# A change to a kernel

A Trainium2 kernel in raw Bass. Each change is traced through the code before it is run; then its result is given, and at the end why.

## The inputs

From the reference program:

~~~python
D_MODEL = 1024
BATCH = 1
SEQ = 512
DEPTH = 2
N_MIXERS = 2
N_NSA_LAYERS = (DEPTH + 1) // 2
N_HGRN_LAYERS = DEPTH // 2
NSA_HEADS = 16
NSA_KV_GROUPS = 4
NSA_GROUP_SIZE = NSA_HEADS // NSA_KV_GROUPS
NSA_HEAD_DIM = D_MODEL // NSA_HEADS
NSA_Q_DIM = NSA_HEADS * NSA_HEAD_DIM
NSA_KV_DIM = NSA_KV_GROUPS * NSA_HEAD_DIM
NSA_IN_DIM = NSA_Q_DIM + 6 * NSA_KV_DIM + 3 * NSA_HEADS
CMP_BLOCK = 32
CMP_STRIDE = 16
SEL_BLOCK = 64
N_SELECT = 8
WINDOW = 512
Q_BLOCK = 32
FORCED_SCORE = 1.0e4
REL_BUCKETS = 32
REL_MAX_DISTANCE = 1024
HGRN_EXPAND = 128
HGRN_HEADS = D_MODEL // HGRN_EXPAND
HGRN_KEY_DIM = HGRN_EXPAND
HGRN_VALUE_DIM = D_MODEL // HGRN_HEADS
HGRN_F_DIM = HGRN_HEADS * HGRN_KEY_DIM
HGRN_IN_DIM = 2 * HGRN_F_DIM + 2 * D_MODEL
HGRN_CHUNK = 32
MOE_GROUPS = 4
MOE_EXPERTS_PER_GROUP = 4
MOE_EXPERTS = MOE_GROUPS * MOE_EXPERTS_PER_GROUP
MOE_TOP_K = 2
MOE_FF = 512
MOE_ROW_BLOCK = 128
NORM_EPS = 1e-6
HEAD_DIM = 64
D_FF = 2752
A_HEADS = 6
A_WIDTH = 384
def setup_inputs(seed=0):
    out = dict(first_inputs(seed))
    for name, value in second_inputs(seed + 1).items():
        if name != "x":
            out[name + "_2"] = value
    return out
def setup_inputs(seed=0):
    import zlib
    import numpy as np
    out = dict(_drawn_inputs(seed))
    spreads = {}
    factors = {'norm_g': 3.33,
     'nsa_q_gain': 8.0,
     'nsa_k_gain': 8.0,
     'nsa_cmp_pe': 6.578,
     'hgrn_lower_bounds': 7.655,
     'hgrn_out_gain': 6.9,
     'ffn1_norm_2': 3.292,
     'rwkv_a0_2': 2.866,
     'rwkv_k_k_2': 8.0,
     'rwkv_k_a_2': 4.81,
     'rwkv_ln_w_2': 5.805,
     'rwkv_ln_b_2': 8.0,
     'rwkv_vres_mu_2': 44.427,
     'rwkv_v0_2': 67.989,
     'dsa_kv_norm_2': 8.0,
     'ffn2_norm_2': 4.671,
     'final_norm_2': 22.117}
    for name, (base, spread) in spreads.items():
        noise = np.random.default_rng([zlib.crc32(name.encode()), seed]).standard_normal(out[name].shape)
        drawn = base * np.exp(spread * noise) if base else spread * noise
        out[name] = jnp.asarray(drawn.astype(out[name].dtype))
    for name, factor in factors.items():
        out[name] = (out[name] * factor).astype(out[name].dtype)
    return out
~~~

## The kernel

This version passes the check below. Parts that the changes do not touch are left out, as marked.

~~~python
from contextlib import ExitStack
from itertools import chain
import numpy as np
import concourse.bass as bass
from concourse import mybir
ALU = mybir.AluOpType
ACT = mybir.ActivationFunctionType
F32 = mybir.dt.float32
F32R = mybir.dt.float32r
I32 = mybir.dt.int32
AX = mybir.AxisListType.X
NEG = -1.0e30
# ... lines 13 to 15 left out
SLOT = 4096
ARENA = 26240
# ... lines 18 to 23 stand in the diff
         ("vmu", 1), ("w0", 6), ("a0", 6), ("lora", 768), ("kk", 6), ("ka", 6), ("rk", 6), ("lnw", 6),
# ... lines 25 to 49 left out
    def mark(self, *key):
        self.n += self.step
        if key:
            self.table[key] = self.n
        return self.sem, self.step
    def also(self, *key):
        self.table[key] = self.n
    def at(self, *key):
        return self.sem, self.table[key] if self.final else 0
# ... lines 59 to 61 left out
    def wait_ge(self, sem, value):
        if value > self.known.get(id(sem), 0):
            self.known[id(sem)] = value
            self.e.wait_ge(sem, value)
    def chain(self):
        self.wait_ge(self.sem, self.n)
class Count:
    def op(self, *args, **kw):
        return self
    then_inc = wait_ge = dma_start = indirect_dma_start = matmul = transpose = activation = op
# ... lines 72 to 81 left out
    def take(self, key, *ends):
        i = self.n % len(self.bufs)
        self.n += 1
        self.place[key], self.before_it[key], self.ends[i] = i, self.ends[i], ends
        return self.bufs[i]
    def buf(self, key):
        return self.bufs[self.place.get(key, 0)]
    def before(self, key):
        return [signal.at(*event) for signal, *event in self.before_it[key]]
# ... lines 91 to 93 left out
def by_halves(x):
    return x.rearrange("p (a b) -> p b a", a=2)
def by_pairs(x):
    return x.rearrange("p (b a) -> p a b", a=2)
def in_halves(x):
    return x.rearrange("p (a b) -> p a b", a=2)
# ... lines 100 to 110 left out
def build(nc, T, out):
    ctx = ExitStack()
    with ctx:
# ... lines 114 to 117 left out
        def both(name, n):
            with nc.sbuf_tensor(name, [128, n], F32) as a:
                pass
            return a, sb(name + "_r", [128, n], F32R)
        slot_bufs = [sb(f"slot{i}", [128, SLOT])[:, :] for i in range(NSLOT)]
        xT = sb("xT", [128, 8, 512])
        hflat, hflat_r = both("hT", 4096)
        hT, hTr = (x[:, :].rearrange("p (k t) -> p k t", k=8) for x in (hflat, hflat_r))
# ... lines 126 to 129 left out
        modv = sb("modv", [128, 4, 24])
# ... lines 131 to 133 left out
        which = sb("which", [128, 32])[:, 0:6]
        arena, arena_r = both("arena", ARENA)
        psum = [ctx.enter_context(nc.psum_tensor(f"ps{i}", [128, 512], F32)) for i in range(8)]
# ... lines 137 to 143 stand in the diff
        consts_in, x_in, inputs_in = (Signal(sem(n), 16) for n in ("consts_in", "x_in", "inputs_in"))
# ... lines 145 to 149 left out
        rows_out = [Signal(sem(f"rows_out{i}"), 16) for i in range(2)]
        combined = [Signal(sem(f"combined{i}"), 16) for i in range(8)]
# ... lines 152 to 167 left out
            def take(self, key, *ends):
                return all_banks.take((self.stage, key), *ends)
            def buf(self, key):
                return all_banks.buf((self.stage, key))
            def before(self, key):
                return all_banks.before((self.stage, key))
# ... lines 174 to 183 left out
            def r(self, *shape):
                self.at += -self.at % 64
                return self.f(*shape, of=arena_r)
            def f(self, *shape, of=arena):
                n = int(np.prod(shape))
                assert self.at + n <= self.end, (self.at, n, self.end)
                ap = of[:, self.at:self.at + n]
                self.at += n
                if len(shape) == 2:
                    ap = ap.rearrange("p (a b) -> p a b", a=shape[0])
                if len(shape) == 3:
                    ap = ap.rearrange("p (a b c) -> p a b c", a=shape[0], b=shape[1])
                return ap
# ... lines 197 to 199 left out
        def cn(name):
            o, w = COFF[name]
            return const[:, o:o + w]
        ident, ones, blk = cn("ident"), cn("ones"), cn("blk")
# ... lines 204 to 262 left out
        def lin3_pe(p, c, ps, pieces, name, count, rh, rl, end, kt=8, ready=None, first=0, stacked=False):
# ... lines 264 to 305 left out
        def tok3_pe(p, c, ps, pieces, name, width, rh, rl, end, ready=None):
# ... lines 307 to 324 left out
        def busy_pe(p, bank, count):
            for _ in range(count):
                p.matmul(bank, ident, const[:, 0:bank.shape[-1]], start=True, stop=True, skip_group_check=True)
# ... lines 328 to 339 left out
        def rms_act(a, name, ps, m, dst, bias=None, split=False):
# ... lines 341 to 476 left out
        early, late = adas[0:4], adas[4:]
# ... lines 478 to 533 left out
        ar = Arena()
        Rb = ar.f(16, 512)
        pre.slices = [(arena[:, 4096 + i * SLOT:4096 + (i + 1) * SLOT], weights_in[NSLOT + i]) for i in range(4)]
        ar = Arena(20480)
        pre.sq, pre.rs, pre.tmp = [ar.f(512), ar.f(512)], ar.f(512), [ar.f(512), ar.f(512)]
# ... lines 539 to 541 left out
        pre.ps = Banks("pre")
# ... lines 543 to 637 left out
        ar = Arena()
        ar.at = 8192
        nsa.hl = Arena().r(8, 512)
        nsa.q = ar.f(8, 512)
        nsa.ks, nsa.kw = ar.f(2, 512), ar.f(2, 512)
# ... lines 643 to 648 left out
        mark = ar.at
# ... lines 650 to 654 left out
        nsa.ps = Banks("nsa")
# ... lines 656 to 851 left out
        ar.at = mark
        att = Stage("att")
        att.scores = ring([ar.f(2, 512) for _ in range(4)])
        att.turned = ring([ar.f(2, 512) for _ in range(3)])
# ... lines 856 to 858 left out
        att.ps = banks(0, 1, 2, 3, 4, 5)
        att.ada = banks(6)
        att.out = banks(7)
        att.lo = arena_r[:, 8192:12288].rearrange("p (k t) -> p k t", k=8)
# ... lines 863 to 981 left out
        def att_dve(v, cuts):
# ... lines 983 to 1022 left out
            def scale(u):
# ... lines 1024 to 1106 left out
        def res_dve(v, m, gate, moe):
            edge(dve, m.name)
            route_early_dve(v, moe)
            for i in range(8):
# ... lines 1111 to 1116 left out
                v.scalar_tensor_tensor(out=in_halves(xT[:, i, :]), in0=by_pairs(m.ps.buf((m.name, "out", i))),
                                       scalar=gate[:, i:i + 1],
                                       in1=in_halves(xT[:, i, :]), op0=ALU.mult, op1=ALU.add).then_inc(*dve.mark(m.name, "out", i))
        def moe_plan(l, resid):
# ... lines 1121 to 1127 left out
            m.first, m.second = banks(3), banks(4)
# ... lines 1129 to 1131 left out
            m.ext = [ar.f(SLOT) for _ in range(4)]
            m.rows = by4(m.ext[2])
            m.lg = ar.f(4, 20)
            m.root, m.rs, m.warm = ar.f(4), ar.f(4), ar.f(1)
# ... lines 1136 to 1142 stand in the diff
            m.row_end = lambda t4, hf: (act if t4 else dve).at(m.name, "row", t4, hf)
# ... lines 1144 to 1152 left out
            m.Lt = arena_r[:, ar.at:ar.at + 1024].rearrange("p (a b) -> p a b", a=8)
            assert ar.at + 1024 <= 5 * 4096
            m.xg = [ar.f(1024) for _ in range(2)]
            m.xh, m.xl = ([hflat_r[:, o:o + 1024] for o in (h, 2048 + h)] for h in (0, 1024))
            m.gsb = [ar.f(512) for _ in range(2)]
            m.spare = arena[:, ar.at:ar.at + 512]
# ... lines 1159 to 1164 stand in the diff
            m.steps = [[(t - 1, part, j) for part in range(2) for j in range(4) if 0 <= t - 1 < NB]
# ... lines 1166 to 1168 left out
            m.w = ring(list(zip(slot_bufs + m.ext[0:3], weights_in)))
            m.ps = Banks(m.name)
            m.yd = yrow[l]
            m.l = l
            return m
        def moe_sp(s, m):
# ... lines 1175 to 1200 left out
            for eng in (pe, act, dve):
                sp.wait_ge(*eng.at(n, "cuts used"))
# ... lines 1203 to 1260 left out
        def moe_pe(p, m):
# ... lines 1262 to 1303 left out
            pe.wait_ge(*dve.at(n, "first block"))
# ... lines 1305 to 1339 left out
            def up(b):
                xh, xl = m.xh[b % 2], m.xl[b % 2]
                for side, end in ((0, (act, n, "silu", b)), (1, (dve, n, "gated", b))):
# ... lines 1343 to 1345 left out
                    for j in range(4):
# ... lines 1347 to 1351 left out
                        for u in range(2):
                            k, cs = 2 * j + u, slice(u * 512, u * 512 + 512)
                            ks = slice(k * 128, k * 128 + 128)
                            p.matmul(bank, xh[:, ks], by_halves(hi[:, cs]), start=k == 0, stop=False, skip_group_check=True)
                            p.matmul(bank, xl[:, ks], by_halves(hi[:, cs]), start=False, stop=False, skip_group_check=True)
                            t = p.matmul(bank, xh[:, ks], by_halves(lo[:, cs]), start=False, stop=k == 7, skip_group_check=True)
# ... lines 1358 to 1364 stand in the diff
                pe.wait_ge(*dve.at(n, "a lo", b))
                for k in range(4):
# ... lines 1367 to 1370 left out
                    ks = slice(k * 128, k * 128 + 128)
                    for hf in range(2):
                        cs = slice(hf * 512, hf * 512 + 512)
                        p.matmul(bank[hf], ah[:, ks], by_halves(hi[:, cs]), start=k == 0, stop=False, skip_group_check=True)
                        p.matmul(bank[hf], al[:, ks], by_halves(hi[:, cs]), start=False, stop=False, skip_group_check=True)
# ... lines 1376 to 1385 stand in the diff
                    up(t - 1)
                if t == 1:
# ... lines 1388 to 1407 stand in the diff
            n = m.name
# ... lines 1409 to 1412 left out
        def route_tile_act(a, m, k):
            n = m.name
            act.wait_ge(*m.resid(k))
            a.activation(m.h[:, k, :], xT[:, k, :], ACT.Identity, scale=Acol[:, m.j, k:k + 1]).then_inc(*act.mark(n, "h", k))
            if k > 1:
                act.wait_ge(*pool.at(n, "sum", k - 2))
            a.activation(m.sq[k % 2], xT[:, k, :], ACT.Square).then_inc(*act.mark(n, "sq", k))
# ... lines 1420 to 1431 left out
        def moe_act(a, m, norm=None, cuts=None):
# ... lines 1433 to 1442 left out
            act.wait_ge(*pe.at(n, "cuts used"))
# ... lines 1444 to 1446 left out
            act.wait_ge(*dve.at(n, "second less first"))
            a.activation(m.w2, m.d, ACT.Exp).then_inc(*act.mark(n, "second exp"))
            act.wait_ge(*dve.at(n, "factor"))
            for t4 in range(1, 4):
                for hf in range(2):
                    act.wait_ge(*pe.at(n, "row", t4, hf))
                    a.activation(m.rows[:, t4, hf * 512:hf * 512 + 512], m.rps.buf((t4, hf)), ACT.Copy,
                                 scale=m.rs[:, t4:t4 + 1]).then_inc(*act.mark(n, "row", t4, hf))
            def turned(b, hf):
                return ps.buf(("x", b, hf)) if b else (m.first if hf else m.second).buf(("x", hf))
            def x_hi(b):
                if b > 1:
                    act.wait_ge(*pe.at(n, "used", b - 2, 1, 3))
# ... lines 1460 to 1468 left out
            def silu(b):
                if b > 1:
                    act.wait_ge(*pe.at(n, "a turned", b - 2))
                act.wait_ge(*pe.at(n, "used", b, 0, 3))
                a.activation(m.gsb[b % 2], ps.buf(("up", b, 0)), ACT.Silu).then_inc(*act.mark(n, "silu", b))
            def y(b):
                act.wait_ge(*pe.at(n, "y", b))
                if b > 1:
                    act.wait_ge(*rows_out[b % 2].at(n, b - 2))
                for hf in range(2):
                    a.activation(m.ysb[b % 2][:, hf * 512:hf * 512 + 512], ps.buf(("y", b, hf)), ACT.Copy) \
                        .then_inc(*act.mark(n, "y", b, hf))
# ... lines 1481 to 1486 stand in the diff
                for i in range(len(m.steps[t])):
# ... lines 1488 to 1498 stand in the diff
                    if i == 9 and t == NB:
# ... lines 1500 to 1516 stand in the diff
                for dt in range(8):
                    norm_act(a, norm, dt)
        def route_early_dve(v, m):
            n = m.name
            shift = modv[:, m.j, 0:8]
            v.tensor_tensor(m.shifts, m.router, shift.unsqueeze(2).to_broadcast([128, 8, 20]), ALU.mult).then_inc(*dve.mark())
            v.tensor_tensor(m.diag, ident.unsqueeze(1).to_broadcast([128, 8, 128]),
                            shift.unsqueeze(2).to_broadcast([128, 8, 128]), ALU.mult).then_inc(*dve.mark(n, "shift diagonal"))
        def moe_dve(v, m, norm=None, cuts=None):
# ... lines 1526 to 1529 left out
            def tt(o, x, y, op, *key):
                dve.chain()
                v.tensor_tensor(o, x, y, op).then_inc(*dve.mark(*key))
            def ts(o, x, s1, s2, op0, op1, *key):
# ... lines 1534 to 1538 left out
            def stt(o, x, s1, y, op0, op1, *key):
                dve.chain()
                v.scalar_tensor_tensor(out=o, in0=x, scalar=s1, in1=y, op0=op0, op1=op1).then_inc(*dve.mark(*key))
# ... lines 1542 to 1583 left out
            for hf in range(2):
                hs = slice(hf * 512, hf * 512 + 512)
                dve.wait_ge(*act.at(n, "shift row", hf))
                dve.wait_ge(*pe.at(n, "row", 0, hf))
                v.scalar_tensor_tensor(out=m.rows[:, 0, hs], in0=m.rps.buf((0, hf)), scalar=m.rs[:, 0:1],
                                       in1=m.shift_row[:, hs], op0=ALU.mult, op1=ALU.add).then_inc(*dve.mark(n, "row", 0, hf))
            bank = m.second.buf("ranks")
            dve.wait_ge(*pe.at(n, "ranks"))
            rank, iota = bank[:, 0:64].rearrange("p (a e) -> p a e", a=4), cn("iota")
# ... lines 1593 to 1599 left out
            v.tensor_tensor_scan(m.end, ones[:, 0:16], m.nb, 0.0, ALU.mult, ALU.add).then_inc(*dve.mark())
# ... lines 1601 to 1615 left out
            for jj in range(2):
                tt(m.Rt[:, 4 * jj:4 * jj + 4, :], m.Rt[:, 4 * jj:4 * jj + 4, :].bitcast(F32),
                   cn("tid").unsqueeze(2).to_broadcast([128, 4, NB + 1]), ALU.mult)
            tt(m.Lt, iota.unsqueeze(1).to_broadcast([128, 8, 128]), m.lo.unsqueeze(2).to_broadcast([128, 8, 128]), ALU.is_equal,
# ... lines 1620 to 1623 left out
            tt(m.cmpb, iota[:, 0:nx].unsqueeze(2).to_broadcast([128, nx, 16]), m.end.unsqueeze(1).to_broadcast([128, nx, 16]),
               ALU.is_ge)
            reduce(m.ebf, m.cmpb, ALU.add)
# ... lines 1627 to 1632 stand in the diff
                reduce(m.sg, m.ex, ALU.add)
                invert(m.sg)
                dve.wait_ge(*act.at(n, "second exp"))
                ts(m.d, m.w2, 1.0, None, ALU.add, None)
                invert(m.d)
                tt(m.w1, m.d, m.sg, ALU.mult)
                tt(m.w2, m.w2, m.w1, ALU.mult, n, "mix weights")
            def turned(b, hf):
                return ps.buf(("x", b, hf)) if b else (m.first if hf else m.second).buf(("x", hf))
            def x_lo(b):
                for hf in range(2):
                    hs = slice(hf * 512, hf * 512 + 512)
                    dve.wait_ge(*act.at(n, "x hi", b, hf))
                    v.tensor_tensor(m.xl[b % 2][:, hs], turned(b, hf), m.xh[b % 2][:, hs].bitcast(F32),
                                    ALU.subtract).then_inc(*dve.mark(n, "x lo", b, hf))
# ... lines 1648 to 1651 left out
            def gated(b):
                dve.wait_ge(*act.at(n, "silu", b))
                dve.wait_ge(*pe.at(n, "used", b, 1, 3))
                v.tensor_tensor(m.gsb[b % 2], m.gsb[b % 2], ps.buf(("up", b, 1)), ALU.mult) \
                    .then_inc(*dve.mark(n, "gated", b))
            for t in range(NB + 2):
# ... lines 1658 to 1661 left out
                for i in range(len(m.steps[t])):
# ... lines 1663 to 1671 left out
                    if i == 7 and t == 1:
# ... lines 1673 to 1705 stand in the diff
        def moe_pool(g, m):
# ... lines 1707 to 1709 left out
            for b in range(1, NB):
                if b > 2:
                    pool.wait_ge(*pe.at(n, "x turned", b - 2, 1))
# ... lines 1713 to 1727 stand in the diff
        ar = Arena()
# ... lines 1729 to 1732 left out
        ar = Arena(4 * 4096)
        hg.R0, hg.rows = ar.f(2, 8, 128), ar.f(2, 8, 128)
        hg.spans = Arena(5 * 4096).r(1024)
        ar = Arena(5 * 4096 + 1024)
        hg.places = ar.f(320)
        hg.after, hg.diag1 = hg.places[:, 0:128], hg.places[:, 288:320]
# ... lines 1739 to 1743 left out
        ar = Arena(ARENA - 4096)
        hg.hi, hg.kx = [ar.r(4, 128) for _ in range(2)], [ar.f(512) for _ in range(2)]
        hg.AT, hg.ke, hg.sq, hg.St = ar.f(512), ar.f(384), ar.f(512), [ar.f(128) for _ in range(3)]
        hg.X = [hflat[:, i * 2048:i * 2048 + 2048] for i in range(2)]
        hg.cuts = Cuts("hgrn", [rows_job(T["hgrn"][i], 512) for i in range(4)]
                       + [tiles_job(T["hgrn"][4 + i]) for i in range(4)])
        hg.ps = Banks("hgrn")
# ... lines 1751 to 1771 left out
        def hg_sums_pe(p, m):
# ... lines 1773 to 1784 stand in the diff
            pe.wait_ge(*act.at("hgrn", "x rows"))
            for t4 in range(4):
# ... lines 1787 to 1808 stand in the diff
            v.tensor_tensor(hg.lb, sm("hl0"), sm("hl1"), ALU.max).then_inc(*dve.mark())
            dve.chain()
            v.tensor_tensor(hg.t1, sm("hl0"), hg.lb, ALU.subtract).then_inc(*dve.mark())
            v.tensor_tensor(hg.t2, sm("hl1"), hg.lb, ALU.subtract).then_inc(*dve.mark("hgrn", "bound less top"))
# ... lines 1813 to 1820 left out
            v.tensor_tensor(hg.oml, hg.t1, hg.oml, ALU.mult).then_inc(*dve.mark("hgrn", "bounds"))
        def hg_proj_pe(p):
# ... lines 1823 to 1829 left out
            p.matmul(bank, ones, m.gsb[0], start=True, stop=True, skip_group_check=True).then_inc(*pe.mark("hgrn", "factor"))
# ... lines 1831 to 1836 left out
            for b in range(2):
                for hf in range(2):
# ... lines 1839 to 1842 left out
                    for h in range(4):
                        t = p.matmul(bank[:, h * 128:h * 128 + 128], hg.R0[:, b, 4 * hf + h, :], ident, start=True, stop=True,
# ... lines 1845 to 1850 left out
            lin3_pe(p, hg.cuts, hg.ps, pieces, ("hgrn", "proj"), 16, hTr, hg.hl, lambda i: (act, "hgrn", "proj", i))
# ... lines 1852 to 1858 stand in the diff
                .then_inc(*act.mark("hgrn", "root"))
            for k in range(8):
                act.wait_ge(*dve.at("hgrn", "whole", k))
                a.activation(hTr[:, k, :], hg_tmp(k), ACT.Identity,
                             bias=modv[:, 2, k:k + 1]).then_inc(*act.mark("hgrn", "x hi", k))
# ... lines 1864 to 1867 left out
            for s_ in range(4):
                hs = slice(4 * (s_ % 2), 4 * (s_ % 2) + 4)
# ... lines 1870 to 1880 left out
                for t4 in range(4):
                    if s_ < 2:
                        bank = by4(hg.ps.buf(("hgrn", "f", s_, t4)))
                        act.wait_ge(*pe.at("hgrn", "f", s_))
                        a.activation(chunk_of(hg.L, hs, t4), bank, ACT.Sigmoid).then_inc(*act.mark())
# ... lines 1886 to 1898 left out
                if s_ > 1:
                    act.wait_ge(*dve.at("hgrn", "f", s_ - 2))
                    a.activation(hg.L[:, hs, :], hg.L[:, hs, :], ACT.Ln).then_inc(*act.mark("hgrn", "log", s_ - 2))
# ... lines 1902 to 1910 left out
        def hg_proj_dve(v):
# ... lines 1912 to 1916 left out
            v.tensor_tensor(by4(m.gsb[0]), ident.unsqueeze(1).to_broadcast([128, 4, 128]),
                            hg.rs.unsqueeze(2).to_broadcast([128, 4, 128]), ALU.mult).then_inc(*dve.mark("hgrn", "factor diagonal"))
# ... lines 1919 to 1933 left out
            for s_ in range(4):
                hs = slice(4 * (s_ % 2), 4 * (s_ % 2) + 4)
                for i in range((1, 3, 0, 0)[s_], 8):
                    cut_lo(v, c, 8 * s_ + i + 3)
                if s_ < 2:
                    for t4 in range(4):
# ... lines 1940 to 1944 left out
                        v.tensor_tensor(x, x, hg.rows[:, 1, hs, :], ALU.mult).then_inc(*dve.mark())
                        v.tensor_tensor(k, k, hg.rows[:, 1, hs, :], ALU.mult).then_inc(*dve.mark())
                        dve.chain()
                        v.tensor_tensor(x, x, hg.rows[:, 0, hs, :], ALU.add).then_inc(*dve.mark("hgrn", "f", s_))
# ... lines 1949 to 1953 left out
                        v.tensor_copy(hg.v[:, hs, t4, :], by4(hg.ps.buf(("hgrn", "v", s_ - 2, t4)))) \
# ... lines 1955 to 1959 left out
        def hg_scan_pe(p):
# ... lines 1961 to 2089 left out
            for s, (t, half) in enumerate(hg.parts):
# ... lines 2091 to 2107 left out
                for k in range(4 * half, 4 * half + 4):
                    ks = slice(k % 4 * 128, k % 4 * 128 + 128)
# ... lines 2110 to 2123 left out
        def hg_scan_act(a):
# ... lines 2125 to 2170 left out
            def roots(g):
                hs = slice(16 * g, 16 * g + 16)
# ... lines 2173 to 2183 left out
            def y_hi(h):
                act.wait_ge(*dve.at("hgrn", "y", h))
                a.activation(hg.Lr[:, h, :], hg.q[:, h, :], ACT.Copy).then_inc(*act.mark("hgrn", "y hi", h))
# ... lines 2187 to 2235 left out
        def hg_scan_dve(v):
# ... lines 2237 to 2276 left out
                v.tensor_copy(hg.St[0], bank[:, 0:128]).then_inc(*dve.mark("hgrn", "S", h, 0))
# ... lines 2278 to 2285 left out
                v.tensor_copy(hg.ss[:, 4 * h:4 * h + 4], hg.misc.buf(("sums", h))[:, 0:4]).then_inc(*dve.mark("hgrn", "sums", h))
            def factors(g):
                hs = slice(16 * g, 16 * g + 16)
                dve.wait_ge(*act.at("hgrn", "roots", g))
                v.reciprocal(hg.ss[:, hs], hg.ss[:, hs]).then_inc(*dve.mark("hgrn", "factors", g))
            def y(h):
                dve.wait_ge(*pool.at("hgrn", "gated", h))
                dve.wait_ge(*pe.at("hgrn", "spread", h))
                v.scalar_tensor_tensor(out=hg.q[:, h, :], in0=hg.q[:, h, :], scalar=sm("out_gain"),
                                       in1=hg.misc.buf(("spread", h)), op0=ALU.mult, op1=ALU.mult) \
                    .then_inc(*dve.mark("hgrn", "y", h))
            def y_lo(h):
                dve.wait_ge(*act.at("hgrn", "y hi", h))
                v.tensor_tensor(hg.ktr[:, h, :], hg.q[:, h, :], hg.Lr[:, h, :].bitcast(F32), ALU.subtract) \
                    .then_inc(*dve.mark("hgrn", "y lo", h))
# ... lines 2301 to 2359 left out
                g.tensor_tensor(k, k, hg.ke, ALU.mult).then_inc(*pool.mark("hgrn", "ke", h))
# ... lines 2361 to 2368 left out
                g.tensor_tensor(hg.q[:, h, :], hg.q[:, h, :], hg.g[:, h, :], ALU.mult).then_inc(*pool.mark("hgrn", "gated", h))
# ... lines 2370 to 2515 left out
        def mix_plan(l):
# ... lines 2517 to 2560 left out
            early, late = slot_bufs[1], slot_bufs[0]
# ... lines 2562 to 2640 left out
        def mix_proj_pe(p, m):
# ... lines 2642 to 2646 left out
            for s, i in enumerate(m.order):
# ... lines 2648 to 2667 left out
                elif s == 11:
# ... lines 2669 to 2672 left out
                    for t4 in range(4):
                        ts = slice(t4 * 128, t4 * 128 + 128)
# ... lines 2675 to 2681 left out
        def mix_proj_act(a, m):
            n, c = m.name, m.cuts
            side = index_act(a, m)
            for s in range(len(m.order) + 2):
                first, second = mix_cuts(m, s)
                for i in first:
                    cut_hi(a, c, i)
                if 0 < s <= len(m.order):
                    i = m.order[s - 1]
                    if i is None:
                        for t4 in range(4):
                            act.wait_ge(*pe.at(n, "tok"))
                            a.activation(m.rv[:, t4, :], m.ps.buf((n, "tok", t4))[:, 0:256], ACT.Identity,
                                         scale=rs_col[:, t4:t4 + 1]).then_inc(*act.mark(n, "tok", t4))
# ... lines 2696 to 2735 left out
        def mix_proj_dve(v, m):
# ... lines 2737 to 2767 left out
            for s in range(len(m.order) + 3):
                first, second = mix_cuts(m, s)
# ... lines 2770 to 2942 left out
        def index_act(a, m):
            n = m.name
            u = 0
            for qt in range(1, 4):
                w = (qt + 1) * 128
                for h in range(8):
# ... lines 2949 to 2953 left out
                    a.activation(m.rel[u % 2][:, 0:w], m.ps.buf(("index", qt, h))[:, 0:w], ACT.Relu,
                                 scale=0.125 * 8 ** -0.5).then_inc(*act.mark(n, "relu", qt, h))
# ... lines 2956 to 3123 left out
            def take(key, *end):
                bank = ps.take(key, *end)
                for e in ps.before(key):
                    pe.wait_ge(*e)
                return bank
# ... lines 3129 to 3234 left out
            def tt(o, x, y, op, *key):
                dve.chain()
                v.tensor_tensor(o, x, y, op).then_inc(*dve.mark(*key))
# ... lines 3238 to 3307 left out
            def take(what, end):
                bank = [m.cps.take((what, i, r), end(r)) for r in range(2)]
                for r in range(2):
                    for e in m.cps.before((what, i, r)):
                        pe.wait_ge(*e)
                return bank
# ... lines 3314 to 3436 left out
            def take(key, *end):
                bank = ps.take(key, *end)
                for e in ps.before(key):
                    pe.wait_ge(*e)
                return bank
# ... lines 3442 to 3533 left out
        PARTS = [(j, ks, t) for j in range(2) for ks in ((4, 5, 6, 7), (3, 0, 1, 2)) for t in range(4)]
# ... lines 3535 to 3703 left out
        fin.ps = Banks("fin")
# ... lines 3705 to 3935 left out
    m1 = _rows(a["moe_w1"]).reshape(32, 1, 128, 4096)
    m3 = _rows(a["moe_w3"]).reshape(32, 1, 128, 4096)
    m2 = _rows(a["moe_w2"]).reshape(32, 1, 128, 4096)
# ... lines 3939 to 4009 left out
~~~

## The check

Each version is built for the chip and then run in the instruction-level simulator with its race detector on. The run must end, and the outputs must be finite and agree with the reference within bounds. A version can fail by a data race, a semaphore race, a deadlock, NaN or inf, wrong values, a read of memory that it has not written, or a refusal by the build. The simulator fills memory that was never written with NaN and refuses most reads of bytes that still belong to an earlier tile. The race detector takes semaphore waits and drains, with what follows from them, as order. Queue order serves between TensorE's matmuls and transposes, except in the row-tile case below; on another engine it does not order a compute instruction's write after an earlier compute instruction's read, whatever the distance. It also counts as data races, when nothing orders them, two engines on one PSUM bank and 32-partition quadrant, reads included; two matmuls from different row tiles of one tiling mode into one bank and quadrant; and two Pool instructions in which different Q7 cores both read or both write the same 16 partitions, the cores being counted from each operand's start partition. A wait on an engine's compute instruction covers its earlier compute instructions. Most reads of SBUF or PSUM bytes last written under another tensor's name are refused, padding included.

## Change 1, to the kernel above

~~~diff
--- before.py
+++ after.py
@@ -18,6 +18,8 @@
 AEND = ARENA - 2048
 NB = 23
 NE = 16
+TAIL = 2
+NG = NB - TAIL
 SMALL = [("c", 8), ("ada_b", 96), ("norm_g", 32), ("q_gain", 1), ("k_gain", 3), ("pe_k", 32), ("pe_v", 32),
          ("w2k", 128), ("w2v", 128), ("hl0", 8), ("hl1", 8), ("out_gain", 1),
          ("router", 2 * 160), ("f1n", 16), ("mixn", 16), ("f2n", 16), ("finn", 8), ("mu", 20),
@@ -137,7 +139,7 @@
         rdram = nc.dram_tensor("rdram", (16, 640), F32).ap()
         skew = nc.dram_tensor("skew", (16, 128 * 641), F32).ap()
         hrow = nc.dram_tensor("hrow", (512, 1024), F32).ap()
-        yrow = [nc.dram_tensor(f"yrow{i}", (NB * 128, 1024), F32).ap() for i in range(2)]
+        yrow = [nc.dram_tensor(f"yrow{i}", (NG * 128, 1024), F32).ap() for i in range(2)]
         pe, act, dve, pool = (Engine(sem(f"{n}_done")) for n in ("pe", "act", "dve", "pool"))
         sp = Engine(sem("sp_none"))
         weights_in = [Signal(sem(f"weights_in{i}"), 16) for i in range(NSLOT + 5)]
@@ -1136,7 +1138,10 @@
             m.mx, m.ex, m.sg, m.oh = ar.f(4), ar.f(4, 4), ar.f(4), ar.f(4, 4)
             m.el, m.eq, m.count, m.fresh = ar.f(4, 4), ar.f(4, 4), ar.f(16), ar.f(16)
             m.o1, m.o2, m.prod = ar.f(4, 4), ar.f(4, 4), ar.f(4, 16)
-            m.m1, m.m2, m.w1, m.w2, m.d = ar.f(4), ar.f(4), ar.f(4), ar.f(4), ar.f(4)
+            m.m1, m.m2, m.w12, m.d = ar.f(4), ar.f(4), ar.f(8), ar.f(4)
+            m.w1, m.w2, m.kept = m.w12[:, 0:4], m.w12[:, 4:8], ar.f(8)
+            m.late, m.lo1, m.late_lo, m.late_w = ar.f(TAIL, 8), ar.f(8), ar.f(TAIL, 8), ar.f(TAIL, 8)
+            m.spot_lo, m.spot_w, m.share = ar.f(TAIL, 4), ar.f(TAIL, 4), ar.f(TAIL)
             m.H, m.pk = ar.f(2, 64), ar.f(2, 64)
             m.in_blocks, m.in_first = ar.f(8), ar.f(4)
             m.M16, m.nb, m.end, m.jump = ar.f(64), ar.f(16), ar.f(16), ar.f(16)
@@ -1159,6 +1164,13 @@
             assert ar.at + 512 <= 5 * 4096 + 1024
             m.ah, m.al = [ar.r(512) for _ in range(2)], [ar.r(512) for _ in range(2)]
             m.ysb = [ar.f(1024) for _ in range(2)]
+            m.spot_r = [ar.r(512) for _ in range(TAIL)]
+            m.spot = m.xg[(NB - 2) % 2].rearrange("p (a b) -> p a b", a=4 * TAIL)
+            m.picked = [m.ext[2][:, i * 1024:i * 1024 + 1024] for i in range(4)] + m.xg \
+                + [hflat[:, o:o + 1024] for o in (1024, 3072)]
+            m.sums = [m.ext[0][:, i * 1024:i * 1024 + 1024] for i in range(4)]
+            m.yh, m.yl = ([arena_r[:, o + i * 1024:o + i * 1024 + 1024] for i in range(TAIL)]
+                          for o in (SLOT, SLOT + 2048))
             cut_r = [arena_r[:, 3 * SLOT:3 * SLOT + 2048], arena_r[:, 3 * SLOT + 2048:4 * SLOT],
                      wbuf_r[:, 0:2048], wbuf_r[:, 2048:4096]]
             m.pairs = ring([(x[:, 0:1024], x[:, 1024:2048]) for x in cut_r])
@@ -1358,7 +1370,7 @@
                         t.then_inc(*pe.mark(n, "used", b, side, j))
             def down(b):
                 ah, al = m.ah[b % 2], m.al[b % 2]
-                bank = [ps.take(("y", b, hf), (act, n, "y", b, hf)) for hf in range(2)]
+                bank = [ps.take(("y", b, hf), (act, n, "y", b, hf) if b < NG else (dve, n, "y lo", b)) for hf in range(2)]
                 for hf in range(2):
                     for e in ps.before(("y", b, hf)):
                         pe.wait_ge(*e)
@@ -1376,10 +1388,34 @@
                         t = p.matmul(bank[hf], ah[:, ks], by_halves(lo[:, cs]), start=False, stop=k == 3, skip_group_check=True)
                     t.then_inc(*pe.mark(n, "used", b, 2, k))
                 pe.also(n, "y", b)
+            def turn_spots():
+                bank = [ps.take(("spot", i), (act, n, "spot", i)) for i in range(TAIL)] + [ps.take("share", (act, n, "share"))]
+                pe.wait_ge(*pool.at(n, "spots"))
+                for i in range(TAIL):
+                    for e in ps.before(("spot", i)):
+                        pe.wait_ge(*e)
+                    for t4 in range(4):
+                        t = p.transpose(bank[i][:, t4 * 128:t4 * 128 + 128], m.spot[:, 4 * i + t4, :], ident)
+                    t.then_inc(*pe.mark(n, "spot turned", i))
+                for e in ps.before("share"):
+                    pe.wait_ge(*e)
+                for i in range(TAIL):
+                    for t4 in range(4):
+                        t = p.matmul(bank[TAIL][:, i:i + 1], m.spot[:, 4 * i + t4, :], m.spot_w[:, i, t4:t4 + 1],
+                                     start=i == 0 and t4 == 0, stop=t4 == 3, skip_group_check=True)
+                t.then_inc(*pe.mark(n, "share"))
+            def put(bank, i, dt, first):
+                ks = slice(dt * 128, dt * 128 + 128)
+                pe.wait_ge(*dve.at(n, "y lo", NG + i))
+                p.matmul(bank, m.yh[i][:, ks], by_halves(m.spot_r[i]), start=first, stop=False, skip_group_check=True)
+                return p.matmul(bank, m.yl[i][:, ks], by_halves(m.spot_r[i]), start=False, stop=i == TAIL - 1,
+                                skip_group_check=True)
             index()
             for t in range(NB + 2):
                 if 1 < t < NB:
                     turn_x(t)
+                if t == NB:
+                    turn_spots()
                 if 1 <= t - 2 < NB - 1:
                     turn_a(t - 2)
                 if 0 <= t - 1 < NB:
@@ -1388,20 +1424,21 @@
                     turn_x(1)
                 if 0 <= t - 2:
                     down(t - 2)
-            out = [[ps.take(("out", hf, i), (dve, n, "out" if hf else "half", 2 * i + 1)) for i in range(4)] for hf in range(2)]
-            for hf in range(2):
-                for i in range(4):
-                    for e in ps.before(("out", hf, i)):
+            out = [ps.take(("out", dt), (dve, n, "out", dt)) for dt in range(8)]
+            for dt in range(6):
+                for e in ps.before(("out", dt)):
+                    pe.wait_ge(*e)
+                put(out[dt], 0, dt, True)
+            for dt in range(8):
+                if dt > 5:
+                    for e in ps.before(("out", dt)):
                         pe.wait_ge(*e)
-            busy_pe(p, out[0][0], 12)
-            for t4 in range(4):
-                pe.wait_ge(*dve.at(n, "mixed", t4))
-                for dt in range(8):
-                    o = dt % 2 * 256 + t4 % 2 * 128
-                    p.transpose(out[t4 // 2][dt // 2][:, o:o + 128], m.ext[t4][:, dt * 128:dt * 128 + 128], ident) \
-                        .then_inc(*pe.mark(n, "turned", t4, dt))
-                if t4 < 3:
-                    busy_pe(p, out[1][3][:, 384:512], 4)
+                    put(out[dt], 0, dt, True)
+                for t4 in range(4):
+                    pe.wait_ge(*dve.at(n, "mixed", t4))
+                    p.matmul(out[dt][:, t4 * 128:t4 * 128 + 128], m.sums[t4][:, dt * 128:dt * 128 + 128], ident, start=False,
+                             stop=False, is_transpose=True, skip_group_check=True)
+                put(out[dt], 1, dt, False).then_inc(*pe.mark(n, "turned", dt))
             if m.l == 0:
                 hg_sums_pe(p, m)
         def route_early_act(a, m):
@@ -1481,6 +1518,25 @@
             def y_out(b):
                 act.wait_ge(*act.at(n, "y", b, 1))
                 a.dma_start(m.yd[b * 128:b * 128 + 128, :], m.ysb[b % 2]).then_inc(*rows_out[b % 2].mark(n, b))
+            def spots():
+                for i in range(TAIL):
+                    act.wait_ge(*pe.at(n, "spot turned", i))
+                    a.activation(in_halves(m.spot_r[i]), by_pairs(ps.buf(("spot", i))), ACT.Copy) \
+                        .then_inc(*act.mark(n, "spot", i))
+                act.wait_ge(*pe.at(n, "share"))
+                a.activation(m.share, ps.buf("share")[:, 0:TAIL], ACT.Copy).then_inc(*act.mark(n, "share"))
+            def y_hi(b):
+                act.wait_ge(*pe.at(n, "y", b))
+                act.wait_ge(*dve.at(n, "lo", NB - 1, 2, 3))
+                act.wait_ge(*act.at(n, "share"))
+                for hf in range(2):
+                    a.activation(m.yh[b - NG][:, hf * 512:hf * 512 + 512], ps.buf(("y", b, hf)), ACT.Copy,
+                                 scale=m.share[:, b - NG:b - NG + 1]).then_inc(*act.mark(n, "y hi", b, hf))
+            def weighted(t4):
+                y0 = m.picked[2 * t4]
+                act.wait_ge(*pool.at(n, "kept"))
+                act.wait_ge(*combined[2 * t4].at(n))
+                a.activation(y0, y0, ACT.Copy, scale=m.kept[:, t4:t4 + 1]).then_inc(*act.mark(n, "weighted", t4))
             for t in range(NB + 2):
                 if t == 0:
                     x_hi(0)
@@ -1488,11 +1544,13 @@
                     piece = next(ahead, None)
                     if piece is not None:
                         moe_hi(a, m, piece)
-                    if i == 0 and t > 2:
+                    if i == 0 and 2 < t < NG + 3:
                         y(t - 3)
                     if i == (6 if t == 1 else 1) and t < NB:
                         x_hi(t)
-                    if i == 2 and t > 2:
+                    if i == 1 and t == NB:
+                        spots()
+                    if i == (1 if t == NG + 2 else 2) and 2 < t < NG + 3:
                         y_out(t - 3)
                     if i == 2 and 1 < t <= NB:
                         a_hi(t - 2)
@@ -1500,17 +1558,14 @@
                         a_hi(t - 1)
                     if i == 4 and 0 < t <= NB:
                         silu(t - 1)
-            y(NB - 1)
-            y_out(NB - 1)
+            y_hi(NG)
+            for t4 in range(4):
+                weighted(t4)
+            y_hi(NB - 1)
             for i in range(4 if m.l else 3):
                 cut_hi(a, cuts, i)
             if m.l == 0:
                 hg_bounds_act(a)
-            act.wait_ge(*dve.at(n, "mix weights"))
-            for t4 in range(4):
-                y0 = m.ext[t4][:, 0:1024]
-                act.wait_ge(*combined[2 * t4].at(n))
-                a.activation(y0, y0, ACT.Copy, scale=m.w1[:, t4:t4 + 1]).then_inc(*act.mark(n, "weighted", t4))
             if m.l == 0:
                 hg_squares_act(a, m)
             if norm is not None:
@@ -1627,6 +1682,7 @@
             ts(m.ebf, m.ebf, NE - 1.0, None, ALU.min, None)
             copy(m.ebi, m.ebf, n, "experts")
             def mix_weights():
+                stt(m.in_blocks, m.hi, NG - 0.5, m.in_blocks, ALU.is_lt, ALU.mult)
                 ts(m.in_blocks, m.in_blocks, 128.0, None, ALU.mult, None)
                 copy(m.slot_i, m.in_blocks)
                 dve.wait_ge(*act.at(n, "group exp"))
@@ -1673,33 +1729,37 @@
                         gated(0)
                     if i == 8 and t <= NB:
                         gated(t - 1)
-            mix_weights()
+                    if i == 10 and t == 2:
+                        mix_weights()
+            def y_lo(b):
+                for hf in range(2):
+                    hs = slice(hf * 512, hf * 512 + 512)
+                    dve.wait_ge(*act.at(n, "y hi", b, hf))
+                    v.scalar_tensor_tensor(out=m.yl[b - NG][:, hs], in0=ps.buf(("y", b, hf)), scalar=m.share[:, b - NG:b - NG + 1],
+                                           in1=m.yh[b - NG][:, hs].bitcast(F32), op0=ALU.mult, op1=ALU.subtract) \
+                        .then_inc(*dve.mark(n, "y lo", b))
+            def mixed(t4):
+                y0, y1 = m.picked[2 * t4:2 * t4 + 2]
+                dve.wait_ge(*act.at(n, "weighted", t4))
+                dve.wait_ge(*combined[2 * t4 + 1].at(n))
+                v.scalar_tensor_tensor(out=m.sums[t4], in0=y1, scalar=m.kept[:, 4 + t4:5 + t4], in1=y0, op0=ALU.mult, op1=ALU.add) \
+                    .then_inc(*dve.mark(n, "mixed", t4))
+            def onto(dt):
+                dve.wait_ge(*pe.at(n, "turned", dt))
+                v.scalar_tensor_tensor(out=xT[:, dt, :], in0=ps.buf(("out", dt)), scalar=modv[:, m.j, 16 + dt:17 + dt],
+                                       in1=xT[:, dt, :], op0=ALU.mult, op1=ALU.add).then_inc(*dve.mark(n, "out", dt))
+            y_lo(NG)
+            for t4 in range(4):
+                mixed(t4)
+            y_lo(NB - 1)
             for i in range(4 if m.l else 3):
                 cut_lo(v, cuts, i)
             if m.l == 0:
                 hg_bounds_dve(v)
-            def mixed(t4):
-                y0, y1 = m.ext[t4][:, 0:1024], m.ext[t4][:, 1024:2048]
-                dve.wait_ge(*act.at(n, "weighted", t4))
-                dve.wait_ge(*combined[2 * t4 + 1].at(n))
-                v.scalar_tensor_tensor(out=y0, in0=y1, scalar=m.w2[:, t4:t4 + 1], in1=y0, op0=ALU.mult, op1=ALU.add) \
-                    .then_inc(*dve.mark(n, "mixed", t4))
-            def onto(hf, dt):
-                ts = slice(256 * hf, 256 * hf + 256)
-                dve.wait_ge(*pe.at(n, "turned", 2 * hf + 1, dt | 1))
-                v.scalar_tensor_tensor(out=xT[:, dt, ts], in0=ps.buf(("out", hf, dt // 2))[:, dt % 2 * 256:dt % 2 * 256 + 256],
-                                       scalar=modv[:, m.j, 16 + dt:17 + dt], in1=xT[:, dt, ts], op0=ALU.mult, op1=ALU.add) \
-                    .then_inc(*dve.mark(n, "out" if hf else "half", dt))
-            mixed(0)
-            mixed(1)
             for dt in range(8):
-                onto(0, dt)
-            mixed(2)
-            mixed(3)
-            for dt in range(8):
+                onto(dt)
                 if norm is not None and dt > 1:
                     norm_dve(v, norm, dt - 2)
-                onto(1, dt)
             if norm is not None:
                 norm_dve(v, norm, 6)
                 norm_dve(v, norm, 7)
@@ -1713,15 +1773,43 @@
                 g.indirect_dma_start(m.xg[b % 2], None, hrow,
                                      bass.IndirectOffsetOnAxis(ap=m.idx[:, b:b + 1], axis=0)) \
                     .then_inc(*gathered[b % 2].mark(n, b))
-            pool.wait_ge(*dve.at(n, "mix weights"))
-            pool.wait_ge(*pe.at(n, "y", NB - 1))
+            spots_pool(g, m)
             for i in range(2):
-                pool.wait_ge(*rows_out[i].at(n, NB - 1 - (NB - 1 - i) % 2))
+                pool.wait_ge(*rows_out[i].at(n, NG - 1 - (NG - 1 - i) % 2))
+            pool.wait_ge(*pe.at(n, "x turned", NB - 1, 1))
+            pool.wait_ge(*pe.at(n, "share"))
+            pool.wait_ge(*pe.at(n, "used", NG, 1, 3))
+            pool.wait_ge(*dve.at(n, "lo", NG - 1, 2, 3))
             for i in range(8):
                 jj, t4 = i % 2, i // 2
-                g.indirect_dma_start(m.ext[t4][:, jj * 1024:jj * 1024 + 1024], None, m.yd,
+                g.indirect_dma_start(m.picked[i], None, m.yd,
                                      bass.IndirectOffsetOnAxis(ap=m.sl_i[jj][:, t4:t4 + 1], axis=0)) \
                     .then_inc(*combined[i].mark(n))
+        def spots_pool(g, m):
+            n, iota = m.name, cn("iota")
+            def both(x):
+                return x.unsqueeze(1).to_broadcast([128, TAIL, 8])
+            def tt(o, x, y, op, *key):
+                pool.chain()
+                g.tensor_tensor(o, x, y, op).then_inc(*pool.mark(*key))
+            pool.wait_ge(*dve.at(n, "mix weights"))
+            for i in range(TAIL):
+                g.tensor_scalar(m.late[:, i, :], m.hi, float(NG + i), None, ALU.is_equal).then_inc(*pool.mark())
+            g.tensor_scalar(m.lo1, m.lo, 1.0, None, ALU.add).then_inc(*pool.mark())
+            g.tensor_scalar(m.kept, m.hi, NG - 0.5, None, ALU.is_lt).then_inc(*pool.mark())
+            tt(m.late_lo, m.late, both(m.lo1), ALU.mult)
+            tt(m.late_w, m.late, both(m.w12), ALU.mult)
+            tt(m.kept, m.kept, m.w12, ALU.mult, n, "kept")
+            tt(m.spot_lo, m.late_lo[:, :, 0:4], m.late_lo[:, :, 4:8], ALU.add)
+            tt(m.spot_w, m.late_w[:, :, 0:4], m.late_w[:, :, 4:8], ALU.add)
+            pool.chain()
+            g.tensor_scalar(m.spot_lo, m.spot_lo, 1.0, None, ALU.subtract).then_inc(*pool.mark())
+            pool.wait_ge(*pe.at(n, "x turned", NB - 2, 1))
+            pool.chain()
+            for i in range(TAIL):
+                for t4 in range(4):
+                    g.tensor_scalar(m.spot[:, 4 * i + t4, :], iota, m.spot_lo[:, i, t4:t4 + 1], None, ALU.is_equal) \
+                        .then_inc(*pool.mark(n, "spots"))
         hg = Stage("hgrn")
         hg.hl = Arena(ARENA - 4096).r(8, 512)
         hg.root, hg.rs = tiny[:, 44:48], tiny[:, 48:52]
@@ -1773,12 +1861,11 @@
             bank = hg.ps.take("rows", (act, "hgrn", "x rows"))
             for e in hg.ps.before("rows"):
                 pe.wait_ge(*e)
-            for hf, ts in enumerate((slice(0, 256), slice(256, 512))):
-                for k in range(8):
-                    c = k % 4 * 32
-                    pe.wait_ge(*act.at("hgrn", "x sq", k, hf))
-                    p.matmul(bank[c:c + 32, ts], ones[:, 0:32], hg_sq(m, k, hf), start=k < 4, stop=k > 3,
-                             skip_group_check=True).then_inc(*pe.mark("hgrn", "x sums", k, hf))
+            for k in range(8):
+                c = k % 4 * 32
+                pe.wait_ge(*act.at("hgrn", "x sq", k))
+                p.matmul(bank[c:c + 32, :], ones[:, 0:32], hg_sq(m, k), start=k < 4, stop=k > 3,
+                         skip_group_check=True).then_inc(*pe.mark("hgrn", "x sums", k))
             bank = hg.ps.take("sums", (act, "hgrn", "root"))
             for e in hg.ps.before("sums"):
                 pe.wait_ge(*e)
@@ -1787,22 +1874,20 @@
                 t = p.matmul(bank[:, t4:t4 + 1], m.gsb[1][:, t4 * 128:t4 * 128 + 128], corners, start=True, stop=True,
                              skip_group_check=True)
             t.then_inc(*pe.mark("hgrn", "x col"))
-        def hg_sq(m, k, hf):
-            o = k % 2 * 512 + hf * 256
-            return m.xg[k // 2 % 2][:, o:o + 256]
+        def hg_sq(m, k):
+            o = k % 2 * 512
+            return m.xg[k // 2 % 2][:, o:o + 512]
         def hg_bounds_act(a):
             act.wait_ge(*dve.at("hgrn", "bound less top"))
             a.activation(hg.t1, hg.t1, ACT.Exp).then_inc(*act.mark())
             a.activation(hg.t2, hg.t2, ACT.Exp).then_inc(*act.mark("hgrn", "bound exp"))
             a.activation(hg.root, eps[:, 0:1].to_broadcast([128, 4]), ACT.Sqrt).then_inc(*act.mark())
         def hg_squares_act(a, m):
-            for hf, done in enumerate(("half", "out")):
-                for k in range(8):
-                    if k > 3:
-                        act.wait_ge(*pe.at("hgrn", "x sums", k - 4, hf))
-                    act.wait_ge(*dve.at(m.name, done, k))
-                    a.activation(hg_sq(m, k, hf), xT[:, k, hf * 256:hf * 256 + 256], ACT.Square) \
-                        .then_inc(*act.mark("hgrn", "x sq", k, hf))
+            for k in range(8):
+                if k > 3:
+                    act.wait_ge(*pe.at("hgrn", "x sums", k - 4))
+                act.wait_ge(*dve.at(m.name, "out", k))
+                a.activation(hg_sq(m, k), xT[:, k, :], ACT.Square).then_inc(*act.mark("hgrn", "x sq", k))
         def hg_tmp(k):
             return moes[0].spare if k % 2 else moes[0].gsb[1]
         def hg_bounds_dve(v):
@@ -1852,7 +1937,7 @@
             edge(pe, "hgrn scan")
         def hg_proj_act(a):
             c, m = hg.cuts, moes[0]
-            act.wait_ge(*pe.at("hgrn", "x sums", 7, 1))
+            act.wait_ge(*pe.at("hgrn", "x sums", 7))
             a.activation(m.gsb[1], hg.ps.buf("rows"), ACT.Copy).then_inc(*act.mark("hgrn", "x rows"))
             act.wait_ge(*pe.at("hgrn", "x col"))
             a.activation(hg.root, hg.ps.buf("sums")[:, 0:4], ACT.Sqrt, scale=1.0 / 1024, bias=eps) \
~~~

### Trace

1. Hunks in order.
 - Constants: `TAIL = 2`, `NG = 21`; `yrow` shrinks to 21*128 rows.
 - Plan: `w12`, `kept`, `late*`, `spot_lo`, `spot_w` and `share` (82 more floats); `spot_r` (2x512 in arena_r); `spot` on xg[1]; `picked` on ext[2], xg and hflat; `sums` on ext[0]; `yh`/`yl` on ext[1].
 - PE: the release of the y banks for b >= 21, `turn_spots`, `put`, and a new output loop over 8 banks.
 - ACT: `spots`, `y_hi`, `weighted`, and new loop conditions.
 - DVE: `mix_weights` moved to t=2, then `y_lo`, `mixed`, `onto`.
 - Pool: `spots_pool` and new waits before the combining gathers.
 - HGRN: squares and sums in whole 512-wide rows, with keys "x sq"/"x sums" losing `hf`.

2. Space. The context line `assert ar.at + 512 <= 5 * 4096 + 1024` bounds ar.at by 20992 at `m.ah`. Adding ah and al 2048, ysb 2048 and spot_r 1024 gives at most 26112, and ARENA is 26240. `Arena(ARENA - 4096).r(8, 512)` implies that the default end is ARENA. Whether the 82 extra floats still satisfy that assert depends on allocations left out.

3. Does `mix_weights` run at all at t=2, i=10? `steps[2]` has 8 entries of block 1, and the rest of the expression is left out; four part-2 entries of block 0 make 12. It waits for "group exp" and "second exp"; "second exp" is issued before ACT's block loop. No cycle shows. `w1` and `w2` are halves of `w12`, in the jj*4+t4 order that `sl_i[jj][:, t4]` uses.

4. Late choices. `in_blocks` is multiplied by `hi < 20.5`, so a late choice reads row 0, a written finite row, and `kept` gives it weight 0. `yd` rows 0..2687 are all stored: `2 < t < NG + 3` runs y(0)..y(20), and y_out(20) comes at t=23, i=1, after y(20) at i=0. Pool's waits come to rows_out[0] at block 20 and rows_out[1] at block 19. These match the last stores.

5. Pool masks. The first four instructions read DVE results after "mix weights". Each `tt` chains, and so does the subtract. `spot` is written after `pe.at(n, "x turned", 21, 1)`; xg[(23-2)%2] = xg[1] held block 21, and block 22 uses xg[0]. PE waits for "spots", which covers `spot_w`. All operands start at partition 0, so the Q7 cores keep their own 16 partitions. Closed.

6. Spot matrix values. spot_lo is lo+1-1 for a late choice and -1 otherwise. One token's two experts differ, so both cannot share a block. The transpose gives [row, token]. With `in_halves(spot_r)` = `by_pairs(bank)`, spot_r[a*256+b] = S[2b+a]; the matmul's `by_halves` sends spot_r[a*256+b] to column 2b+a. The columns are again in token order, as `onto` reads them.

7. Share bank. `start=i == 0 and t4 == 0` clears the bank's bits once. Column 1's first matmul finds a clear bit and overwrites, then accumulates, as the Trainium skill's PSUM page describes for disjoint columns. No column is unwritten when ACT copies 0:2.

8. Bank order. At t=22 the takes are x22 (2), a20, up21 (2), y20 (2). At t=23: spot0, spot1, share, a21, up22 (2), y21 (2); then y22 (2), with a22 somewhere among the hidden calls. With eight banks in the ring, spot0 follows y19's second bank, which ACT frees at t=22. The banks reused by y22 are those of spot1 and share, and ACT's `spots()` at t=23, i=1 frees them without needing down(21). Wherever a22 falls, y22 is the last pair, so out[6] and out[7] wait for "y lo" 22. The first six `put`s thus do not need block 22's result.

9. Tail order. ACT: y_hi(21), weighted 0..3, y_hi(22). DVE: y_lo(21), mixed 0..3, y_lo(22). PE: six puts after "y lo" 21, transposes after "mixed", then put i=1 after "y lo" 22. Pool's gathers need the stores of blocks 19 and 20, "share", blocks up to 22's turn, block 21's up and block 20's weights. Each wait points to something earlier, so there is no deadlock. ACT and DVE touch a y bank one after the other through "y hi" per hf; the next hf is another bank.

10. Do `sums`, `yh` and `picked` overwrite weights still needed? NSLOT is not printed. If it is 2, the ring has 5 buffers, ext[0..2] being 2, 3, 4. Takes in step order: t=22 has 62..64, t=23 has 65..67, t=24 has 68. Take 64 = (20, part 2) is the last in ext[2], 67 = (21, 2) in ext[0], 68 = (22, 2) in ext[1]. Pool waits for "lo" (20,2,3); `y_hi` waits for "lo" (22,2,3); `mixed` follows through "weighted". The waits match the uses exactly, which supports that size.

11. Other picked buffers. hflat 1024 and 3072 are xh[1] and xl[1], last used by block 21, covered by "used", NG, 1, 3. xg[0] is covered by "x turned" 22, and xg[1] by "share". Names: the gathers write hflat and arena, and ACT and DVE read the same names. yh and yl are written and read as arena_r. No bytes are read under another name.

12. Output group. `put` with start=True covers all 512 columns, setting bits; the fp32 transposes with start=False must add. The skill's PSUM page says only transposes of 1- or 2-byte elements never accumulate, and that an fp32 transpose sets bits; an fp32 one adding is consistent with that page, though not stated outright for trn2. Operand order `m.sums`, `ident` gives in.T @ identity. The final put adds block 22. Each group has its own bank. The F32R operands are outputs of ACT or DVE in F32R.

13. Value: yh + yl = share*y, so hi/lo precision is kept. Padding rows have share 0 and finite y. Each token sums its early rows and its spots.

14. HGRN. hg_sq k=0..3 cover both xg buffers; k>3 waits for "x sums" k-4. The first write follows "out" k, hence "turned", hence every "mixed" that read xg. The four 32-column groups each start once in their own quadrant. The final wait "x sums", 7 covers all. "half" has no printed user left.

15. Norm for layer 1: "out" dt still exists, and `norm_dve` follows `onto` by two. PE still reads sums, yh and spot_r while norm begins; norm's scratch is left out, so an overlap there cannot be tested. The same holds for the destinations of the early `cut_hi` pieces.

16. Weighing: no fault follows from the printed lines. The riskiest new access is yh written over ext[1], closed by `act.wait_ge(*dve.at(n, "lo", NB - 1, 2, 3))`; the accumulating fp32 transpose and hidden scratch are the remaining doubts. The forecast is a pass.

Verdict before the run: it passes the check (chance of passing: 77 in 100).

### Result

The version failed with a data race.

~~~text
RaceCondition: Single-core race (core 0)
WRITE(hT) without proper synchronization with prior op READ(hT_r) which is PE instruction #3953, but this WRITE is only synchronized with PE instructions through #3933. The current op is SDMA packets on SWDGE queue 0 (qPoolDynamic) engines 0,1,2,3,4,5,6,7,8,9,10,11,12,13,14,15 (#28 on engine 0).
Prior Instruction I-5977 :  PE Matmult out=[dt.float32@ps3_set:[[512, 128], [1, 512]]] in=[dt.float32r@arena_r_set+12288:[[26240, 128], [1, 256], [256, 2]], dt.float32r@hT_r_set+1024:[[4096, 128], [1, 128]]] start_tensor_calc=False stop_tensor_calc=False tile_size=(128, 128) tile_position=(0, 0) 
Current Instruction I-37946 :  PL DMACopy out=[dt.float32@hT_set+1024:[[4096, 128], [1, 1024]]] in=[dt.float32@yrow0_set:[[1024, 2688], [1, 1024]], dt.int32@arena_set+17364:[[26240, 128], [1, 1]], R[Pool_last_index_37944]] queue=qPoolDynamic mode=Copy oob_is_err=True cce_op=AluOpType.bypass single_packet=False ant_dge_precooked=False  update:S[combined6]+=16
~~~

## Trying a fix

The gather that signals `combined6`, `picked[6]`, writes 1024 columns of hT from column 1024, while a PE matmul may still read `hT_r+1024` beside the cut at `arena_r+12288`. The generator for `m.xh, m.xl` fixes `h` per list: `xh` starts at 0 and 2048, `xl` at 1024 and 3072. So column 1024 is `xl[0]`, not `xh[1]` as step 11 reads it, and the even block 22 uses it. Pool waits for `"used", NG, 1, 3` of block 21 and for `"share"`, which PE issues before `up(NB - 1)`; PE is covered to #3933, not #3953. The change's offset list set this off. The last two buffers must be free once block 21 is used: `xh[1]` and `xl[1]`, at 2048 and 3072. Offset 3072 is already right. Waiting for block 22 instead would tie the gathers to the last up-projection.

~~~diff
--- before.py
+++ after.py
@@ -1168,5 +1168,5 @@
             m.spot = m.xg[(NB - 2) % 2].rearrange("p (a b) -> p a b", a=4 * TAIL)
             m.picked = [m.ext[2][:, i * 1024:i * 1024 + 1024] for i in range(4)] + m.xg \
-                + [hflat[:, o:o + 1024] for o in (1024, 3072)]
+                + [hflat[:, o:o + 1024] for o in (2048, 3072)]
             m.sums = [m.ext[0][:, i * 1024:i * 1024 + 1024] for i in range(4)]
             m.yh, m.yl = ([arena_r[:, o + i * 1024:o + i * 1024 + 1024] for i in range(TAIL)]
~~~

Columns 2048 and 3072 hold `xh[1]` and `xl[1]`, whose last readers are block 21's matmuls, and Pool already waits for `"used", NG, 1, 3`. Block 22 keeps 0 to 2047 to itself. No space or count changes, and `weighted` and `mixed` follow `picked`. The run stopped at this gather, so later faults may be hidden: the accumulating fp32 transposes, the reused weight buffers and scratch in left-out lines. A pass is more likely than not. Chance of passing: 77 in 100.

The patched version passed the check.

The run confirms that columns 2048 and 3072 are free when Pool gathers into them, and that no second fault lay behind the first in this check; the patched version was not run on a chip. The patch cures the fault by choosing the other buffer. It adds no wait and gives up no overlap or part of the change. Offset 3072 needed no mending, and no other printed place repeats the slip.

## Why change 1 failed

The rule is that a DMA may overwrite a buffer whose last reader is a compute instruction on another engine only after a wait that covers that reader. Here the last reader follows from `xh, xl = m.xh[b % 2], m.xl[b % 2]`: index 0 serves the even blocks, whose last is 22.

Before the change the combining gathers wrote only `m.ext[t4]` and waited for `pe.at(n, "y", NB - 1)`, so they never touched `hflat`. A chip is exposed too: the Trainium skill's big-picture page calls unsynchronised concurrent access to the same memory a real hazard. A gather landing early would replace block 22's low parts.

The trace in hindsight. Step 11 went wrong: "hflat 1024 and 3072 are xh[1] and xl[1], last used by block 21". It read the pair as the odd-block halves without expanding the nested generator, so the wait that it quoted was matched with the wrong block for one of the two.

Step 16's "no fault follows from the printed lines" falls with step 11. The buffer count in step 10 recounts correctly (takes 64, 67 and 68), but it rests on an assumed NSLOT of 2. The patched version passed with the accumulating fp32 transposes of step 12 unchanged, so that doubt was not a fault in this check.

To carry over. When a change reuses halves of a double buffer before the last block has finished, expand the expression that defines each half to its offsets, and match each one's parity with the last block that reads it and the block that the wait names.
